# A change to a kernel

A Trainium2 kernel in raw Bass. Each change is traced through the code before it is run; then its result is given, and at the end why.

## The inputs

From the reference program:

~~~python
D_MODEL = 1024
BATCH = 1
SEQ = 512
DEPTH = 2
N_A_LAYERS = DEPTH // 2
N_B_LAYERS = DEPTH - N_A_LAYERS
CONV_WIDTH = 31
D_FF = 2816
FFN_CONV_WIDTH = 3
N_HEADS = 8
HEAD_DIM = 64
V_DIM = 2 * HEAD_DIM
Q_BLOCK = 128
EPS = 1e-6
NEG_INF = -1e30
kernel_name = "yoco_conformer_diffattn_convffn"
_drawn_inputs = setup_inputs
def setup_inputs(seed: int = 0) -> dict:
    key = jax.random.key(seed)
    ks = iter(jax.random.split(key, 40))
    def nrm(shape, scale):
        return jax.random.normal(next(ks), shape, jnp.float32) * scale
    def gain(shape):
        return 1.0 + 0.05 * jax.random.normal(next(ks), shape, jnp.float32)
    na, nbl, d = N_A_LAYERS, N_B_LAYERS, D_MODEL
    qk_width = N_HEADS * 2 * HEAD_DIM
    v_width = N_HEADS * V_DIM
    return {
        "x": nrm((BATCH, SEQ, d), 1.0),
        "conv_norm_g": gain((na, d)),
        "conv_pw1_w": nrm((na, d, 2 * d), d ** -0.5),
        "conv_pw1_b": nrm((na, 2 * d), 0.02),
        "conv_dw_w": nrm((na, CONV_WIDTH, d), CONV_WIDTH ** -0.5),
        "conv_dw_b": nrm((na, d), 0.02),
        "conv_ln_g": gain((na, d)),
        "conv_ln_b": nrm((na, d), 0.02),
        "conv_pw2_w": nrm((na, d, d), d ** -0.5),
        "conv_pw2_b": nrm((na, d), 0.02),
        "kv_norm_g": gain((d,)),
        "w_k": nrm((d, qk_width), d ** -0.5),
        "w_v": nrm((d, v_width), d ** -0.5),
        "k_norm_g": gain((HEAD_DIM,)),
        "attn_norm_g": gain((nbl, d)),
        "w_q": nrm((nbl, d, qk_width), d ** -0.5),
        "q_norm_g": gain((nbl, HEAD_DIM)),
        "lambda_q1": nrm((nbl, HEAD_DIM), 0.1),
        "lambda_k1": nrm((nbl, HEAD_DIM), 0.1),
        "lambda_q2": nrm((nbl, HEAD_DIM), 0.1),
        "lambda_k2": nrm((nbl, HEAD_DIM), 0.1),
        "subln_g": gain((nbl, V_DIM)),
        "w_o": nrm((nbl, v_width, d), v_width ** -0.5),
        "ffn_norm_g": gain((DEPTH, d)),
        "ffn_w_in": nrm((DEPTH, d, 2 * D_FF), d ** -0.5),
        "ffn_dw_w": nrm((DEPTH, FFN_CONV_WIDTH, 2 * D_FF), FFN_CONV_WIDTH ** -0.5),
        "ffn_dw_b": nrm((DEPTH, 2 * D_FF), 0.02),
        "ffn_w_out": nrm((DEPTH, D_FF, d), D_FF ** -0.5),
    }
def setup_inputs(seed=0):
    import zlib
    import numpy as np
    out = dict(_drawn_inputs(seed))
    spreads = {}
    factors = {'conv_ln_b': 2.674,
     'k_norm_g': 3.409,
     'attn_norm_g': 3.393,
     'q_norm_g': 2.799,
     'lambda_k1': 4.885,
     'lambda_q2': 5.458,
     'lambda_k2': 8.0,
     'ffn_dw_b': 2.812}
    for name, (base, spread) in spreads.items():
        noise = np.random.default_rng([zlib.crc32(name.encode()), seed]).standard_normal(out[name].shape)
        drawn = base * np.exp(spread * noise) if base else spread * noise
        out[name] = __import__('jax').numpy.asarray(drawn.astype(out[name].dtype))
    for name, factor in factors.items():
        out[name] = (out[name] * factor).astype(out[name].dtype)
    return out
~~~

## The kernel

This version passes the check below. Parts that the changes do not touch are left out, as marked.

~~~python
import math
from contextlib import ExitStack, contextmanager
import numpy as np
import concourse.bass as bass
from concourse import mybir
F32 = mybir.dt.float32
F32R = mybir.dt.float32r
BF16 = mybir.dt.bfloat16
ALU = mybir.AluOpType
ACT = mybir.ActivationFunctionType
AX_X = mybir.AxisListType.X
P = 128
D = 1024
SEQ = 512
KT = D // P
TB = SEQ // P
TAPS = 31
# ... lines 18 to 20 left out
HEADS = 8
HD = 64
VD = 2 * HD
# ... lines 24 to 26 left out
RING = 2
SLOT = KT * 2 * P
TILE0 = 2
GROUPS = HEADS // 2
CHUNKS = [KT, KT, FT - 2 * KT]
DVE_TILES = [0, 1, 2]
PE_TILES = [3, 4, 5, 6, 7]
PHASES = 4
CH = P // PHASES
OFFSETS = (TAPS + PHASES - 2) // PHASES + 1
BAND_COLS = OFFSETS * P
BAND = (OFFSETS * PHASES + PHASES - 1) * CH
PHASE_SEQ = SEQ // PHASES
PHASE_COLS = PHASE_SEQ + OFFSETS - 1
BANDS = PHASES * len(PE_TILES)
FIRST_PARAMS = 3 * KT
WARM = 14
# ... lines 44 to 49 stand in the diff
    ("conv_norm_g", KT), ("pw1_b", 2 * KT), ("dw_w", KT * TAPS), ("dw_b", KT), ("ln_g", KT), ("ln_b", KT),
    ("pw2_b", KT), ("kv_norm_g", KT), ("attn_norm_g", KT), ("ffn_norm_g", 2 * KT), ("ffn_dw_w", 2 * 2 * FT * FTAPS),
    ("ffn_dw_b", 2 * 2 * FT), ("k_norm_g", 1), ("q_norm_g", 1), ("subln_g", 1),
]
PARAM_AT = {}
N_PARAMS = 0
for _name, _width in PARAM_WIDTHS:
    PARAM_AT[_name] = N_PARAMS
    N_PARAMS += _width
def unit_plan():
# ... lines 60 to 70 left out
    phase("kqv", GROUPS * 3)
# ... lines 72 to 79 left out
PLACE = {b: ORDER.index(b) for b in ORDER}
SET_OF = {b: n for n, blocks in enumerate(SETS) for b in blocks}
COLUMN = {3: 0, 2: 0, 0: 3 * P, 1: 0}
# ... lines 83 to 91 stand in the diff
HELD = 6
# ... lines 93 to 100 stand in the diff
LETTER = {"A": 0, "B": 1, "C": 2}
def attention_schedule(dense, step):
    for i in range(LEAD + 24 * GROUPS):
        dense(*(divmod(i, 24) if i < 24 * GROUPS else (GROUPS, i - 24 * GROUPS)))
        if i >= LEAD:
            h, slot = divmod(i - LEAD, 12)
            for name in SLOTS[slot]:
                if name not in LATE:
                    step(h, name)
# ... lines 110 to 117 stand in the diff
    def mark(self, instruction):
        instruction.then_inc(self.semaphore, 1)
        self.count += 1
# ... lines 121 to 125 left out
        before = self.base + self.count
# ... lines 127 to 131 left out
def trunk(nc, x_t, stream, params, lambdas, out_t):
    with ExitStack() as ctx:
        def sb(name, shape, dtype=F32):
            return ctx.enter_context(nc.sbuf_tensor(name, shape, dtype))
        def sem(name):
            return ctx.enter_context(nc.semaphore(name))
        HOME = 2048
        top = -(-nc.sbuf_base // HOME) * HOME
        def put(name, at, shape, dtype=F32):
            size = 2 if dtype == BF16 else 4
            end = at + -(-math.prod(shape[1:]) * size // 64) * 64
            return nc.alloc_sbuf_tensor_at(name, shape, dtype, offset=at)[(slice(None),) * len(shape)], end
        x, at = put("x", top, [P, KT, SEQ])
        xg_band, _ = put("xg_band", at, [P, XG_BANDS * BAND_COLS])
        xg_hi, at = put("xg_hi", at, [P, KT, SEQ], F32R)
        xg_lo, at = put("xg_lo", at, [P, KT, SEQ], F32R)
        w_raw, at = put("w_raw", at, [P, RING, SLOT])
        w_hi, at = put("w_hi", at, [P, RING, SLOT], F32R)
        w_lo, at = put("w_lo", at, [P, RING, SLOT], F32R)
        wo_hi = xg_hi.rearrange("p (j k) s -> p j (k s)", j=2)
        wo_lo = xg_lo.rearrange("p (j k) s -> p j (k s)", j=2)
        par, at = put("par", at, [P, N_PARAMS])
        ident, at = put("ident", at, [P, P])
        ones, at = put("ones", at, [P, P])
        ident16, at = put("ident16", at, [P, P], BF16)
        mask16, at = put("mask16", at, [P, P], BF16)
        small, at = put("small", at, [P, 128])
        conv_area = -(-at // HOME) * HOME
        at = conv_area
        act_hi, at = put("act_hi", at, [P, KT, SEQ], F32R)
        act_lo, area = put("act_lo", at, [P, KT, SEQ], F32R)
# ... lines 163 to 177 left out
        half = small[:, 56:57]
# ... lines 179 to 182 left out
        sq, at = put("sq", area, [P, 2, SEQ])
        sq_sum, at = put("sq_sum", at, [P, SEQ])
        rs, at = put("rs", at, [P, SEQ])
        ms, own_area = put("ms", at, [P, SEQ])
        UP = SEQ + FTAPS - 1
        ffn_u, at = put("ffn_u", own_area, [P, 4, UP])
        ffn_t, at = put("ffn_t", at, [P, 4, SEQ])
        CP = SEQ + TAPS - 1
        conv_u, at = put("conv_u", conv_area, [P, KT, CP])
        u2, at = put("u2", at, [P, BANDS, PHASE_COLS])
        assert at <= area
        conv_a, at = put("conv_a", own_area, [P, 2, SEQ])
# ... lines 195 to 207 stand in the diff
        kT_hi, at = put("kT_hi", at, [P, SEQ], F32R)
        kT_lo, at = put("kT_lo", at, [P, SEQ], F32R)
        qT_hi, at = put("qT_hi", at, [P, SEQ], F32R)
        qT_lo, at = put("qT_lo", at, [P, SEQ], F32R)
        dT_hi, at = put("dT_hi", at, [P, 10 * P], F32R)
        dT_lo, at = put("dT_lo", at, [P, 10 * P], F32R)
        prob, at = put("prob", at, [P, 2, 2, SEQ])
        o_sb, at = put("o_sb", at, [P, TB, VD])
        bank = [ctx.enter_context(nc.psum_tensor(f"bank{n}", [P, SEQ], F32)) for n in range(8)]
        CONV = (4, 5, 6)
        BIAS = 3
        VAR = 0
        band = nc.dram_tensor("band", (len(PE_TILES), P, BAND), F32, kind="Internal").ap()
# ... lines 221 to 226 stand in the diff
        x_in = [sem(f"x_in{n}") for n in range(KT)]
        w_in = [sem(f"w_in{n}") for n in range(RING)]
        w_first = sem("w_first")
# ... lines 230 to 236 left out
        const_ready = sem("const_ready")
# ... lines 238 to 257 left out
        c_g = sem("c_g")
        c_sig = sem("c_sig")
        c_u = sem("c_u")
# ... lines 261 to 268 stand in the diff
        band_used = sem("band_used")
        band_out = sem("band_out")
        u_split = sem("u_split")
# ... lines 272 to 290 left out
        turned_lo = sem("turned_lo")
        s_done = sem("s_done")
        m_done = sem("m_done")
        e_done = sem("e_done")
        d_done = sem("d_done")
        dt_done = sem("dt_done")
# ... lines 297 to 302 stand in the diff
        oT_done = sem("oT_done")
        oT_h = sem("oT_h")
# ... lines 305 to 309 left out
        def p(name, n=0, width=1):
            at = PARAM_AT[name] + n
            return par[:, bass.ds(at, width)]
# ... lines 313 to 334 left out
        def _(sp):
            sp.dma_start(par[:, 0:FIRST_PARAMS], params[:, 0:FIRST_PARAMS]).then_inc(par_in, 16)
            sp.dma_start(w_raw[:, 0, 0:SLOT // 2], stream[:, 0:SLOT // 2]).then_inc(w_first, 16)
            for k in range(KT):
                sp.dma_start(x[:, k, :], x_t[k * P:(k + 1) * P, :]).then_inc(x_in[k], 16)
                if k == 1:
                    sp.dma_start(w_raw[:, 0, SLOT // 2:SLOT], stream[:, SLOT // 2:SLOT]).then_inc(w_in[0], 16)
# ... lines 342 to 349 stand in the diff
                sp.wait_ge(band_set[tile], 16 * PHASES)
                for r in range(PHASES):
                    sp.dma_start(bass.AP(band_rows.tensor, (tile * PHASES * P + r * CH) * BAND_COLS,
# ... lines 353 to 388 stand in the diff
                if n == SB_BANDS:
                    sp.wait_ge(w_lo_done, KT)
                if n == SB_BANDS + RAW_BANDS:
                    sp.wait_ge(tiles, TILE0 + 2 * KT)
                load_band(n)
            n = HOMES
            while n < BANDS:
                if n % PHASES == 0:
                    sp.wait_ge(band_copied[n // PHASES], 16 * PHASES)
                sp.wait_ge(band_used, band_last(n) + 1)
                load_band(n)
                n += 1
                if n == HOMES + SB_BANDS:
                    for j in range(RING):
                        sp.wait_ge(band_used, SB_BANDS + 2 + j)
                        sp.dma_start(w_raw[:, j, :], stream[:, STARTS[KT + j]:STARTS[KT + j + 1]]).then_inc(w_in[j], 16)
            n = KT + RING
            while n < UNITS:
# ... lines 407 to 410 left out
                if n == FIRST["wo"]:
                    for u, pair in enumerate(WO_PAIRS):
                        sp.wait_ge(w_lo_done, n + u - RING + 1)
# ... lines 414 to 418 left out
                with sp.Fori(0, count // RING) as i:
                    for j in range(RING):
                        sp.wait_ge(w_lo_done, n + j - RING + 1 + RING * i)
# ... lines 422 to 425 left out
            for k in range(KT):
                sp.wait_ge(x_new, 3 * KT + k + 1)
                sp.dma_start(out_t[k * P:(k + 1) * P, :], x[:, k, :]).then_inc(out_s, 16)
            sp.wait_ge(out_s, 16 * KT)
        @block.gpsimd
        def _(pool):
            own = Own(pool, pool_own)
            own.mark(pool.memset(ident[:, :], 0.0))
# ... lines 434 to 436 left out
            pool.affine_select(out=ident[:, :], in_=ident[:, :], compare_op=ALU.not_equal, fill=1.0, base=0,
                               pattern=[[-1, P]], channel_multiplier=1).then_inc(const_ready, 1)
            pool.affine_select(out=ident16[:, :], in_=ident16[:, :], compare_op=ALU.not_equal, fill=1.0, base=0,
                               pattern=[[-1, P]], channel_multiplier=1).then_inc(const_ready, 1)
            pool.affine_select(out=mask16[:, :], in_=mask16[:, :], compare_op=ALU.is_ge, fill=NEG, base=0,
# ... lines 442 to 448 stand in the diff
                    pool.wait_ge(sq_done, at + k + 1)
                    if k == 0:
                        pool.tensor_copy(sq_sum, sq[:, k % 2, :]).then_inc(sq_added, 1)
                    else:
                        pool.wait_ge(sq_added, 2 + at + k)
                        pool.tensor_tensor(sq_sum, sq_sum, sq[:, k % 2, :], ALU.add).then_inc(sq_added, 1)
            def power(out, in_, shape):
                return pool.tensor_tensor(out, in_, half.broadcast_to(shape), ALU.pow)
            sum_squares("ffn0")
            sum_squares("kqv")
            def dense(g, q):
                if g == GROUPS or q % 2 == 0:
                    return
                q //= 2
                if q in (5, 8):
                    u = q // 8
                    pool.wait_ge(kq_summed, 2 * g + u + 1)
                    own.wait(own.mark(pool.tensor_scalar(kq_scale, stat, 1.0 / HD, EPS, ALU.mult, ALU.add)))
                    own.wait(own.mark(power(kq_scale, kq_scale, [P, 4 * TB])))
                    by_block = kq_scale.rearrange("p (b c) -> p b c", c=4)
                    pool.tensor_tensor(by_block, by_block, rs_t.rearrange("p (b c) -> p b c", c=1).broadcast_to([P, TB, 4]),
                                       ALU.mult).then_inc(kq_rooted, 1)
            def step(h, name):
                if name == "output":
                    pool.wait_ge(o_squared, h + 1)
                    own.wait(own.mark(pool.tensor_scalar(o_in, o_ms, 1.0 / VD, EPS, ALU.mult, ALU.add)))
                    own.wait(own.mark(power(o_in, o_in, [P, TB])))
                    pool.tensor_tensor(o_scale, o_in, inv[:, h % 2, :, 0], ALU.mult).then_inc(o_root, 1)
            attention_schedule(dense, step)
        @block.scalar
        def _(act):
# ... lines 480 to 487 left out
            def split_gained(n, parts):
# ... lines 489 to 492 left out
                for k in (2 * part + i for part in parts for i in range(2)):
                    cols = slice(k * 2 * P, (k + 1) * 2 * P)
# ... lines 495 to 632 left out
            def dense(g, q):
                if g == GROUPS:
                    if q == 0:
                        split_weights(FIRST["wo"] + 1, 1)
                    if q in (3, 4, 8, 9):
                        j, half = divmod((3, 4, 8, 9).index(q), 2)
                        n = FIRST["wo"] + RING + j
                        cols = slice(half * SLOT // 2, (half + 1) * SLOT // 2)
# ... lines 641 to 654 left out
                if n + 1 == FIRST["wo"]:
                    if q % 8 == 0:
                        act.sem_inc(w_hi_done, 3 * GROUPS)
# ... lines 658 to 664 left out
                if g == 0 and q == 1:
                    act.wait_ge(norm_mm, 3)
                    act.activation(rs_t_in, bank[NORM][:, 0:TB], ACT.Sqrt, bias=eps, scale=1.0 / D).then_inc(norm_ms, 1)
# ... lines 668 to 697 left out
            def step(h, name):
                if name == "turn K":
                    act.wait_ge(turned, 2 * h + 1)
                    act.activation(kT_hi[:, :], bank[7][:, :], ACT.Copy, scale=p("k_norm_g")).then_inc(turned_hi, 1)
                elif name == "turn Q":
# ... lines 703 to 711 stand in the diff
                    act.wait_ge(oT_done, h + 1)
                    act.activation(act_hi[:, h, :], bank[7][:, :], ACT.Copy, scale=gsub).then_inc(oT_h, 1)
                elif name.startswith("score"):
                    exps(h, LETTER[name[-1]])
                elif name.startswith("turn"):
                    d_hi(h, LETTER[name[-1]])
            attention_schedule(dense, step)
# ... lines 719 to 721 left out
        def _(dve):
# ... lines 723 to 727 left out
            def split_gained(n, parts):
                j = n % RING
                for k in (2 * part + i for part in parts for i in range(2)):
                    cols = slice(k * 2 * P, (k + 1) * 2 * P)
# ... lines 732 to 736 left out
            def xg_lo_tile(stage, k):
                scale = p(gains[stage][0], gains[stage][1] + k) if gains[stage] else 1.0
                dve.wait_ge(xg_hi_done, XG[stage] + k + 1)
                dve.scalar_tensor_tensor(out=xg_lo[:, k, :], in0=x[:, k, :], scalar=scale,
                                         in1=xg_hi[:, k, :].bitcast(F32), op0=ALU.mult, op1=sub).then_inc(xg_lo_done, 1)
            own.mark(dve.memset(ones[:, :], 1.0))
            own.mark(dve.memset(u2[:, :, PHASE_COLS - 1:PHASE_COLS], 0.0))
            dve.memset(conv_u[:, :, 0:TAPS - 1], 0.0).then_inc(pad_done, 2)
# ... lines 745 to 753 left out
            first_weights(w_first_hi, slice(0, SLOT // 2)).then_inc(w_first_lo, 1)
            dve.wait_ge(par_in, 16)
            def add_square(stage, k):
                at = SQ[stage]
                dve.wait_ge(sq_done, at + k + 1)
                if k == 1:
                    dve.tensor_tensor(sq_sum, sq[:, 0, :], sq[:, 1, :], ALU.add).then_inc(sq_added, 2)
                else:
                    dve.wait_ge(sq_added, 2 + at + k)
                    dve.tensor_tensor(sq_sum, sq_sum, sq[:, k % 2, :], ALU.add).then_inc(sq_added, 1)
            for k in range(KT):
                dve.wait_ge(x_in[k], 16)
                xg_lo_tile("conv", k)
                if k == 1:
                    first_weights(w_hi_done, slice(SLOT // 2, SLOT)).then_inc(w_lo_done, 1)
# ... lines 769 to 779 left out
            last = [None, None]
            def convolve(count):
                for n, t in taps[:count]:
                    m = DVE_TILES[n]
                    if t == TAPS:
                        own.wait(last[0])
                        own.wait(last[1])
                        last[1] = None
                        dve.tensor_tensor(conv_c[:, m, :], conv_c[:, m, :], conv_b, ALU.add).then_inc(c_done, 1)
# ... lines 789 to 792 left out
                    if t == 1:
# ... lines 794 to 796 left out
                        last[1] = own.mark(dve.tensor_scalar(conv_b, src, w, None, ALU.mult))
# ... lines 798 to 800 left out
                    else:
                        own.wait(last[which])
                    chain = conv_b if which else conv_c[:, m, :]
# ... lines 804 to 809 stand in the diff
                a = own.mark(dve.tensor_tensor(conv_a[:, 0, :], bank[2 * j][:, :], rs, ALU.mult))
                if m > 1:
                    convolve(4 if m < KT - 1 else 2)
                dve.wait_ge(tiles, TILE0 + 2 * m + 2)
                dve.tensor_tensor(conv_a[:, 1, :], bank[2 * j + 1][:, :], rs, ALU.mult).then_inc(c_g, 1)
# ... lines 815 to 818 left out
                own.wait(a)
                dve.wait_ge(c_sig, m + 1)
# ... lines 821 to 828 stand in the diff
            convolve(4)
            dve.tensor_reduce(dw_b_sum, p("dw_b", PE_TILES[0], len(PE_TILES)), AX_X, ALU.add).then_inc(bias_summed, 1)
            dve.wait_ge(lam_in_sem, 16)
            own.wait(own.mark(dve.tensor_tensor(lam_prod, lam_in[:, 0:2], lam_in[:, 2:4], ALU.mult)))
            dve.tensor_reduce(lam_sum, lam_prod, AX_X, ALU.add).then_inc(lam_summed, 1)
            own.mark(dve.tensor_scalar(gq8, p("q_norm_g"), HD ** -0.5, None, ALU.mult))
            own.mark(dve.tensor_scalar(gsub, p("subln_g"), 1.0 - LAM_INIT, None, ALU.mult))
# ... lines 836 to 838 left out
            own.mark(dve.tensor_scalar(dw_b_mean, bank[BIAS][:, 0:1], -1.0 / D, None, ALU.mult))
            dve.wait_ge(c_done, len(DVE_TILES))
            for n in range(KT - 2):
                if n:
                    dve.wait_ge(conv_summed, n)
                if n + 1 in PE_TILES:
                    dve.wait_ge(band_out, PHASES * (n + 2 - PE_TILES[0]))
                if n == len(DVE_TILES) + 1:
                    split_weights(KT + 1, 1)
                dve.tensor_tensor(sq_sum, sq_sum if n else conv_c[:, 0, :], conv_c[:, n + 1, :], ALU.add).then_inc(conv_summed, 1)
# ... lines 849 to 851 left out
            own.wait(own.mark(dve.tensor_scalar(neg_mean, bank[NORM][:, :], -1.0 / D, dw_b_mean, ALU.mult, ALU.add)))
# ... lines 853 to 863 left out
            for k in range(KT + 1):
                if k < KT:
                    dve.tensor_tensor(conv_c[:, k, :], conv_c[:, k, :], rs, ALU.mult).then_inc(y_n, 1)
# ... lines 867 to 917 left out
            def ffn(layer, next_stage):
# ... lines 919 to 922 left out
                for c, count in enumerate(CHUNKS):
# ... lines 924 to 926 left out
                    def unit(i, j, split=True):
                        n, f, t = n0 + j + 2 * i, f0 + j + 2 * i, t0 + j + 2 * i
                        for s in range(2):
# ... lines 930 to 933 left out
                            dve.tensor_tensor(u[:, FTAPS - 1:UP], bank[2 * j + s][:, :], rs, ALU.mult).then_inc(u_done, 1)
# ... lines 935 to 943 left out
                            dve.scalar_tensor_tensor(out=v, in0=u[:, 0:SEQ], scalar=p("ffn_dw_w", w), in1=v,
                                                     op0=ALU.mult, op1=ALU.add).then_inc(taps_done, 1)
                        dve.wait_ge(taps_done, 2 * f + 2)
                        dve.wait_ge(silu_done, f + 1)
                        dve.tensor_tensor(v, v, ffn_t[:, 2 * j, :], ALU.mult).then_inc(prod_done, 1)
                        dve.wait_ge(a_hi_done, KT + f + 1)
                        dve.tensor_tensor(act_lo[:, bass.ds(t - t0, 1), :], v.rearrange("p (a b) -> p a b", a=1),
                                          act_hi[:, bass.ds(t - t0, 1), :].bitcast(F32), sub).then_inc(a_lo_done, 1)
# ... lines 952 to 961 left out
            def dense(g, q):
                if g == GROUPS:
                    if q == 2:
                        split_weights(FIRST["wo"] + 1, 1)
                    if q in PART_ADDED:
                        tile = PART_ADDED[q]
                        dve.wait_ge(part_done, tile + 1)
                        dve.tensor_tensor(x[:, 4 + tile, :], bank[tile][:, :], x[:, 4 + tile, :], ALU.add).then_inc(part_added, 1)
                    if q in (6, 7, 11, 12):
                        j, half = divmod((6, 7, 11, 12).index(q), 2)
                        cols = slice(half * SLOT // 2, (half + 1) * SLOT // 2)
                        dve.wait_ge(w_hi_done, FIRST["wo"] + RING + j + 1)
# ... lines 974 to 981 stand in the diff
                    return
                n = FIRST["kqv"] + 3 * g + q // 8
# ... lines 984 to 986 left out
                elif 2 <= q % 8 < 6:
                    split_gained(n + 1, [q % 8 - 2])
                if q in (14, 19):
# ... lines 990 to 992 left out
                    for half in range(2):
# ... lines 994 to 1004 left out
                if part % 2 == 1:
# ... lines 1006 to 1009 left out
                    if u == 2:
                        dve.wait_ge(v_hi_s, 2 * g + part // 2 + 1)
                        for b in (part - 1, part):
                            of = bank[2 * (n % RING) + part // 2][:, (b % 2) * 2 * P:(b % 2 + 1) * 2 * P]
# ... lines 1014 to 1019 left out
                if q in (5, 8):
# ... lines 1021 to 1024 left out
                    dve.tensor_reduce(stat, kq_sq[:, :, :].rearrange("p b (c d) -> p (b c) d", c=4), AX_X,
                                      ALU.add).then_inc(kq_summed, 1)
            def d_lo(h, n):
# ... lines 1028 to 1032 left out
                got.then_inc(dT_l, 1)
            def maxima(h, n):
                for c in range(2):
                    dve.wait_ge(s_done, component(h, n, c))
                    for b in SETS[n]:
                        dve.tensor_reduce(neg_max[:, 2 * b + c:2 * b + c + 1],
                                          bank[4 + c][:, COLUMN[b]:COLUMN[b] + (b + 1) * P],
                                          AX_X, ALU.max, negate=True).then_inc(m_done, 1)
            def differ(h, n):
# ... lines 1042 to 1050 left out
                own.wait(own.mark(dve.scalar_tensor_tensor(out=ratio[:, rows], in0=inv[:, h % 2, rows, 1], scalar=neg_lam,
                                                           in1=total[:, rows, 0], op0=ALU.mult, op1=ALU.mult)))
                for b in SETS[n]:
                    w = slice(COLUMN[b], COLUMN[b] + (b + 1) * P)
                    dve.scalar_tensor_tensor(out=prob[:, n % 2, 0, w], in0=prob[:, n % 2, 1, w],
                                             scalar=ratio[:, b:b + 1], in1=prob[:, n % 2, 0, w],
                                             op0=ALU.mult, op1=ALU.add).then_inc(d_done, 1)
            def step(h, name):
                if name == "turn K":
                    dve.wait_ge(turned_hi, 2 * h + 1)
                    dve.scalar_tensor_tensor(out=kT_lo[:, :], in0=bank[7][:, :], scalar=p("k_norm_g"),
                                             in1=kT_hi[:, :].bitcast(F32), op0=ALU.mult, op1=sub).then_inc(turned_lo, 1)
                elif name == "turn Q":
# ... lines 1064 to 1072 stand in the diff
                    dve.wait_ge(oT_h, h + 1)
                    dve.scalar_tensor_tensor(out=act_lo[:, h, :], in0=bank[7][:, :], scalar=gsub,
                                             in1=act_hi[:, h, :].bitcast(F32), op0=ALU.mult, op1=sub).then_inc(oT_l, 1)
                elif name == "score A":
                    maxima(h, 0)
                elif name == "score B":
                    differ(h, 0)
                    maxima(h, 1)
                elif name == "turn A":
# ... lines 1082 to 1094 left out
        def _(pe):
# ... lines 1096 to 1129 left out
            def square_add(k):
                pe.wait_ge(sq_done, SQ["ffn1"] + k + 1)
                pe.matmul(bank[NORM][:, :], ones[:, :], sq[:, k % 2, :], start=(k == 0), stop=(k == KT - 1),
                          skip_group_check=True).then_inc(norm_mm if k == KT - 1 else sq_added, 1)
# ... lines 1134 to 1151 left out
            for n in range(BANDS):
# ... lines 1153 to 1162 left out
                if n == 5:
                    pe.wait_ge(bias_summed, 1)
                    pe.wait_ge(banks_free, RING + KT)
                    pe.matmul(bank[BIAS][:, 0:1], ones[:, :], dw_b_sum, start=True, stop=True,
                              skip_group_check=True).then_inc(bias_mm, 1)
# ... lines 1168 to 1199 left out
            def dense(g, q):
                if g == GROUPS:
                    for kind, tile, k in FILL.get(q, []):
                        pe.wait_ge(oT_l, k + 1)
                        if kind == "part":
                            if k == 0 and tile % 2 == 0:
                                begin(FIRST["wo"] + tile // 2)
                            got = passes(bank[tile][:, :], tile // 2, tile % 2, k, act_hi, act_lo, 0, PART - 1)
                            if k == PART - 1:
                                got.then_inc(part_done, 1)
                        elif kind == "held":
                            if k == 0:
                                pe.wait_ge(part_added, tile + 1)
                                pe.wait_ge(w_lo_done, FIRST["wo"] + RING + tile // 2 + 1)
                            passes(bank[tile][:, :], tile // 2, tile % 2, k, act_hi, act_lo, 0, KT - 1, wo_hi, wo_lo)
                        else:
                            if (tile, k) == (0, PART):
                                pe.wait_ge(e_done, 8 * HEADS)
                            passes(bank[WO_LAST[tile]][:, :], tile // 2, tile % 2, k, act_hi, act_lo, PART, KT - 1)
                    return
                at = FIRST_PIECES[q] if g == 0 and q < 4 else q
                u, b = divmod(at // 2, 4)
                n = FIRST["kqv"] + 3 * g + u
                j = n % RING
                if q % 8 == 0:
                    begin(n)
                out = bank[2 * j + b // 2][:, (b % 2) * 2 * P:(b % 2 + 1) * 2 * P]
                for k in range(at % 2 * 4, at % 2 * 4 + 4):
                    if g == 0 and at < 2:
                        xg_ready("kqv")(k)
                    for s, (v, w) in enumerate(((xg_hi, w_hi), (xg_hi, w_lo), (xg_lo, w_hi))):
                        got = pe.matmul(out, v[:, k, b * P:(b + 1) * P], w[:, j, k * 2 * P:(k + 1) * 2 * P],
                                        start=(k == 0 and s == 0 and (g, at) != (0, 2)), stop=(k == KT - 1 and s == 2),
                                        skip_group_check=True)
                if q % 4 == 3:
                    got.then_inc(tiles, 1)
                if g == 0 and q == 2:
                    pe.wait_ge(sq_added, 2 + 3 * KT)
                    for t in range(TB):
                        last = pe.matmul(bank[NORM][:, t:t + 1], sq_sum[:, t * P:(t + 1) * P], ones[:, 0:1],
                                         start=True, stop=True, skip_group_check=True)
                    last.then_inc(norm_mm, 1)
            def turn(h, n):
# ... lines 1243 to 1248 left out
            def scores(h, n):
# ... lines 1250 to 1253 left out
                for b in SETS[n]:
                    qs = slice(b * P, (b + 1) * P)
                    for s, (q, k) in enumerate(((qT_hi, kT_hi), (qT_hi, kT_lo), (qT_lo, kT_hi))):
                        for c in range(2):
                            rows = slice(c * HD, (c + 1) * HD)
                            pe.matmul(block(c, b), q[rows, qs], k[rows, 0:(b + 1) * P],
                                      start=(s == 0 and b == SETS[n][0]), stop=False, skip_group_check=True)
                for c in range(2):
# ... lines 1262 to 1267 stand in the diff
                if name == "turn K":
                    pe.wait_ge(kq_normed, 2 * g + 1)
                    if h >= 2:
                        pe.wait_ge(oT_l, h - 1)
                    for b in range(TB):
                        got = pe.transpose(bank[7][:, b * P:(b + 1) * P], k_sb[:, g % 2, b, cols], ident[:, :])
                    got.then_inc(turned, 1)
                elif name == "turn Q":
                    pe.wait_ge(kq_normed, 2 * g + 2)
                    if h:
                        pe.wait_ge(dT_l, 3 * h)
                    for b in range(TB):
# ... lines 1280 to 1294 stand in the diff
                        got = pe.transpose(bank[7][:, b * P:(b + 1) * P], o_sb[:, b, :], ident[:, :])
                    got.then_inc(oT_done, 1)
                elif name == "score A":
                    pe.wait_ge(turned_lo, 2 * h + 2)
                    scores(h, 0)
# ... lines 1300 to 1305 stand in the diff
                    turn(h, 1)
                elif name == "turn C":
                    pe.wait_ge(dT_l, 3 * h + 2)
                    turn(h, 2)
            attention_schedule(dense, step)
            pe.wait_ge(oT_l, HEADS)
            for tile in range(4):
                passes(bank[tile][:, :], tile // 2, tile % 2, KT - 1, act_hi, act_lo, 0, KT - 1, wo_hi, wo_lo).then_inc(tiles, 1)
            for m in range(3):
# ... lines 1315 to 1317 left out
                passes(bank[WO_LAST[m]][:, :], m // 2, m % 2, KT - 1, act_hi, act_lo, PART, KT - 1).then_inc(tiles, 1)
# ... lines 1319 to 1347 left out
def kernel(**inputs):
# ... lines 1349 to 1352 left out
    params = np.concatenate([
# ... lines 1354 to 1372 left out
    got = _run(nc, [arrays], core_ids=[0]).results[0]["out_t"]
    return np.ascontiguousarray(got.T).reshape(1, SEQ, D)
~~~

## The check

Each version is built for the chip and then run in the instruction-level simulator with its race detector on. The run must end, and the outputs must be finite and agree with the reference within bounds. A version can fail by a data race, a semaphore race, a deadlock, NaN or inf, wrong values, a read of memory that it has not written, or a refusal by the build. The simulator fills memory that was never written with NaN and refuses most reads of bytes that still belong to an earlier tile. The race detector takes semaphore waits and drains, with what follows from them, as order. Queue order serves between TensorE's matmuls and transposes, except in the row-tile case below; on another engine it does not order a compute instruction's write after an earlier compute instruction's read, whatever the distance. It also counts as data races, when nothing orders them, two engines on one PSUM bank and 32-partition quadrant, reads included; two matmuls from different row tiles of one tiling mode into one bank and quadrant; and two Pool instructions in which different Q7 cores both read or both write the same 16 partitions, the cores being counted from each operand's start partition. A wait on an engine's compute instruction covers its earlier compute instructions. Most reads of SBUF or PSUM bytes last written under another tensor's name are refused, padding included.

## Change 1, to the kernel above

~~~diff
--- before.py
+++ after.py
@@ -44,6 +44,8 @@
 RAW_BANDS = 3
 SB_BANDS = 3
 XG_BANDS = 7
+BAND_AT = (PHASES - 1) * CH
+Dblock = 3
 HOMES = SB_BANDS + RAW_BANDS + XG_BANDS
 AGAIN = [n for n in range(HOMES) if not SB_BANDS <= n < SB_BANDS + RAW_BANDS]
 PARAM_WIDTHS = [
@@ -83,9 +85,9 @@
 TRI = {b: b * (b + 1) // 2 * P for b in ORDER}
 def component(h, n, c):
     return 8 * h + 2 * PLACE[SETS[n][0]] + (c + 1) * len(SETS[n])
-SLOTS = [["turn K"], [], ["turn C"], ["turn Q"], ["output"], ["score A"], ["norm output"], ["score B"],
+SLOTS = [["turn K"], [], ["turn C"], ["turn Q"], ["output"], ["output end", "score A"], ["norm output"], ["score B"],
          [], ["turn A", "turn output"], ["score C"], ["turn B"]]
-LATE = ("turn C", "output", "norm output", "turn output")
+LATE = ("turn C", "output", "output end", "norm output", "turn output")
 LEAD = 20
 WO_PAIRS = [2, 3, 0, 1]
 PART = 5
@@ -93,8 +95,8 @@
 FILL = {q: [("part",) + divmod(n, PART) for n in (2 * q, 2 * q + 1)] for q in range(10)}
 for n in range(4 * HELD):
     FILL.setdefault(10 + 10 * n // (4 * HELD), []).append(("held",) + divmod(n, HELD))
-FILL.update({LEAD + 1: [("held", 0, 6), ("held", 1, 6)], LEAD + 2: [("held", 2, 6), ("held", 3, 6)],
-             LEAD + 3: [("last", m, k) for m in range(3) for k in (PART, PART + 1)]})
+ENDING = [("held", m, HELD) for m in range(4)] + [("last", m, k) for m in range(3) for k in (PART, PART + 1)]
+FILL.update({LEAD: ENDING[0:2], LEAD + 1: ENDING[2:3], LEAD + 3: ENDING[3:7], LEAD + 5: ENDING[7:10]})
 SQUARE_AT = {0: 4, 2: 5, 4: 6, 5: 7}
 FIRST_PIECES = [0, 2, 1, 3]
 PART_ADDED = {3: 0, 5: 1, 8: 2, 10: 3}
@@ -110,8 +112,9 @@
                 elif h:
                     step(h - 1, name)
     for n, name in enumerate(LATE):
+        dense(GROUPS, LEAD + n)
         step(HEADS - 1, name)
-        dense(GROUPS, LEAD + n)
+    dense(GROUPS, LEAD + len(LATE))
 class Own:
     def __init__(self, engine, semaphore):
         self.engine, self.semaphore, self.base, self.count = engine, semaphore, 0, 0
@@ -195,13 +198,14 @@
         conv_b, at = put("conv_b", at, [P, SEQ])
         conv_c, at = put("conv_c", at, [P, KT, SEQ])
         ln_sq, at = put("ln_sq", at, [P, 2, SEQ])
-        band_sb, at = put("band_sb", at, [P, SB_BANDS * BAND_COLS])
-        zeros = band_sb[:, SB_BANDS * BAND_COLS - BAND:SB_BANDS * BAND_COLS]
+        band_sb, at = put("band_sb", at, [P, max(SB_BANDS * BAND_COLS, Dblock * BAND)])
+        dblock = band_sb[:, 0:Dblock * BAND].rearrange("p (n c) -> p n c", n=Dblock)
+        taken, at = put("taken", at, [P, CH])
         neg_mean = conv_a[:, 0, :]
         lam_in, at = put("lam_in", at, [P, 4, HD])
         lam_prod, at = put("lam_prod", at, [P, 2, HD])
-        v_hi, at = put("v_hi", area, [P, 2, TB, 2 * VD], F32R)
-        v_lo, at = put("v_lo", at, [P, 2, TB, 2 * VD], F32R)
+        v_both, at = put("v_both", area, [P, 2, 2, TB, 2 * VD], F32R)
+        v_hi, v_lo = v_both[:, 0], v_both[:, 1]
         k_sb, at = put("k_sb", at, [P, 2, TB, 2 * P])
         q_sb, at = put("q_sb", at, [P, 2, TB, 2 * P])
         kq_sq, at = put("kq_sq", at, [P, TB, 2 * P])
@@ -221,6 +225,7 @@
         band_rows = nc.dram_tensor("band_rows", (BANDS * P, BAND_COLS), F32, kind="Internal").ap()
         NORM = 7
         WO_LAST = (4, 5, 6, 2)
+        OUT = (7, 7, 6, 6)
         par_in = sem("par_in")
         par_rest = sem("par_rest")
         lam_in_sem = sem("lam_in")
@@ -261,8 +266,9 @@
         pad_done = sem("pad_done")
         c_tap = sem("c_tap")
         c_done = sem("c_done")
-        zeros_set = sem("zeros_set")
-        band_zero = [sem(f"band_zero{n}") for n in range(len(PE_TILES))]
+        taken_set = sem("taken_set")
+        band_edges = sem("band_edges")
+        band_made = sem("band_made")
         band_set = [sem(f"band_set{n}") for n in range(len(PE_TILES))]
         band_copied = [sem(f"band_copied{n}") for n in range(len(PE_TILES))]
         band_in = [sem(f"band_in{n}") for n in range(HOMES)]
@@ -297,6 +303,7 @@
         dT_h = sem("dT_h")
         dT_l = sem("dT_l")
         o_done = sem("o_done")
+        o_added = sem("o_added")
         o_squared = sem("o_squared")
         o_root = sem("o_root")
         o_normed = sem("o_normed")
@@ -342,8 +349,10 @@
             sp.dma_start(w_raw[:, 1, :], stream[:, STARTS[1]:STARTS[2]]).then_inc(w_in[1], 16)
             sp.dma_start(par[:, FIRST_PARAMS:N_PARAMS], params[:, FIRST_PARAMS:N_PARAMS]).then_inc(par_rest, 16)
             sp.dma_start(lam_in, lambdas).then_inc(lam_in_sem, 16)
-            def fill(tile):
-                sp.dma_start(bass.AP(band.tensor, tile * P * BAND, [[BAND, P], [1, BAND]]), zeros).then_inc(band_zero[tile], 16)
+            def store_band(tile):
+                sp.wait_ge(band_made, tile + 1)
+                sp.dma_start(bass.AP(band.tensor, tile * P * BAND, [[BAND, P], [1, BAND]]), dblock[:, tile % Dblock, :]
+                             ).then_inc(band_set[tile], 16)
             def load_band(n):
                 sp.dma_start(band_home(n), band_rows[n * P:(n + 1) * P, :]).then_inc(band_in[band_slot(n)], 16)
             def copy_bands(tile):
@@ -353,36 +362,25 @@
                                          [[BAND_COLS, CH], [P * BAND_COLS, PHASES], [1, BAND_COLS]]),
                                  bass.AP(band.tensor, tile * P * BAND + r * CH, [[BAND, CH], [CH * BAND, PHASES], [1, BAND_COLS]])
                                  ).then_inc(band_copied[tile], 16)
-            def scatter(tile):
-                sp.wait_ge(band_zero[tile], 16)
-                for g in range(PHASES):
-                    sp.dma_start(bass.AP(band.tensor, (tile * PHASES + g) * CH * BAND + (PHASES - 1) * CH,
-                                         [[BAND + 1, CH], [CH, TAPS]]),
-                                 bass.AP(params.tensor, g * CH * N_PARAMS + PARAM_AT["dw_w"] + PE_TILES[tile] * TAPS,
-                                         [[N_PARAMS, CH], [1, TAPS]]),
-                                 allow_slow_non_contiguous=True).then_inc(band_set[tile], 16)
-            sp.wait_ge(zeros_set, 1)
             def load_unit(n):
                 sp.wait_ge(w_lo_done, n - RING + 1)
                 sp.dma_start(w_raw[:, n % RING, :], stream[:, STARTS[n]:STARTS[n + 1]]).then_inc(w_in[n % RING], 16)
             load_unit(2)
-            for tile in range(len(PE_TILES)):
-                fill(tile)
             load_unit(3)
-            scatter(0)
             load_unit(4)
-            scatter(1)
+            store_band(0)
+            store_band(1)
+            copy_bands(0)
             load_unit(5)
-            scatter(2)
-            copy_bands(0)
-            scatter(3)
+            copy_bands(1)
+            store_band(2)
+            store_band(3)
+            copy_bands(2)
+            copy_bands(3)
             load_unit(6)
-            copy_bands(1)
-            scatter(4)
-            copy_bands(2)
+            store_band(4)
+            copy_bands(4)
             load_unit(7)
-            copy_bands(3)
-            copy_bands(4)
             for n in range(HOMES):
                 if n % PHASES == 0:
                     sp.wait_ge(band_copied[n // PHASES], 16 * PHASES)
@@ -442,7 +440,8 @@
                                pattern=[[-1, P]], channel_multiplier=1).then_inc(const_ready, 1)
             pool.memset(half[:, :], -0.5).then_inc(const_ready, 1)
             pool.wait_ge(const_ready, 4)
-            pool.memset(zeros, 0.0).then_inc(zeros_set, 1)
+            pool.memset(dblock[:, :, 0:BAND_AT], 0.0).then_inc(band_edges, 1)
+            pool.memset(dblock[:, :, BAND_AT + TAPS * CH:BAND], 0.0).then_inc(band_edges, 1)
             def sum_squares(stage):
                 at = SQ[stage]
                 for k in range(KT):
@@ -703,9 +702,9 @@
                     act.wait_ge(turned, 2 * h + 2)
                     act.activation(qT_hi[:, :], bank[6][:, :], ACT.Copy, scale=gq8).then_inc(turned_hi, 1)
                 elif name == "output":
-                    act.wait_ge(o_done, h + 1)
                     for b in range(TB):
-                        got = act.activation(o_sb[:, b, :], bank[7][:, b * VD:(b + 1) * VD], ACT.Square,
+                        act.wait_ge(o_added, 2 * h + b // 2 + 1)
+                        got = act.activation(bank[OUT[b]][:, b % 2 * 2 * VD:b % 2 * 2 * VD + VD], o_sb[:, b, :], ACT.Square,
                                              scale=inv[:, h % 2, b, 0:1], accum_out=o_ms[:, b:b + 1])
                     got.then_inc(o_squared, 1)
                 elif name == "turn output":
@@ -804,6 +803,15 @@
                     last[which] = own.mark(dve.scalar_tensor_tensor(out=chain, in0=src, scalar=w, in1=chain,
                                                                     op0=ALU.mult, op1=ALU.add))
                 del taps[:count]
+            def make_band(tile):
+                dve.wait_ge(taken_set, 1)
+                dve.wait_ge(band_edges, 2)
+                if tile >= Dblock:
+                    dve.wait_ge(band_set[tile - Dblock], 16)
+                dve.tensor_tensor(dblock[:, tile % Dblock, BAND_AT:BAND_AT + TAPS * CH].rearrange("p (t c) -> p t c", c=CH),
+                                  p("dw_w", PE_TILES[tile] * TAPS, TAPS).rearrange("p (t c) -> p t c", c=1).broadcast_to([P, TAPS, CH]),
+                                  taken.rearrange("p (t c) -> p t c", t=1).broadcast_to([P, TAPS, CH]),
+                                  ALU.mult).then_inc(band_made, 1)
             for m in range(KT):
                 j = m % RING
                 dve.wait_ge(tiles, TILE0 + 2 * m + 1)
@@ -821,8 +829,12 @@
                 dve.sem_inc(banks_free, 1)
                 if m == 0:
                     dve.wait_ge(par_rest, 16)
+                    dve.wait_ge(const_ready, 4)
+                    dve.tensor_reduce(taken, ident.rearrange("p (b c) -> p c b", c=CH), AX_X, ALU.add).then_inc(taken_set, 1)
                 dve.scalar_tensor_tensor(out=conv_u[:, m, TAPS - 1:CP], in0=conv_a[:, 0, :], scalar=p("pw1_b", m),
                                          in1=conv_a[:, 1, :], op0=ALU.add, op1=ALU.mult).then_inc(c_u, 1)
+                for tile in {0: (0, 1), 1: (2, 3), 2: (4,)}.get(m, ()):
+                    make_band(tile)
                 convolve(4)
                 if 0 < m < KT - 2:
                     split_weights(m + 2, j)
@@ -974,8 +986,8 @@
                         got = dve.tensor_tensor(wo_lo[:, j, cols], w_raw[:, j, cols], wo_hi[:, j, cols].bitcast(F32), sub)
                         if half == 1:
                             got.then_inc(w_lo_done, 1)
-                    if q in (16, 20):
-                        j = (16, 20).index(q)
+                    if q in (16, 21):
+                        j = (16, 21).index(q)
                         cols = slice(0, PART * 2 * P)
                         dve.wait_ge(w_hi_first, j + 1)
                         own.mark(dve.tensor_tensor(w_lo[:, j, cols], w_raw[:, j, cols], w_hi[:, j, cols].bitcast(F32), sub))
@@ -1064,9 +1076,15 @@
                     dve.wait_ge(turned_hi, 2 * h + 2)
                     dve.scalar_tensor_tensor(out=qT_lo[:, :], in0=bank[6][:, :], scalar=gq8,
                                              in1=qT_hi[:, :].bitcast(F32), op0=ALU.mult, op1=sub).then_inc(turned_lo, 1)
+                elif name == "output":
+                    for half in range(2):
+                        dve.wait_ge(o_done, 2 * h + half + 1)
+                        both = bank[OUT[2 * half]][:, :].rearrange("p (b s d) -> p b d s", s=2, d=VD)
+                        dve.tensor_reduce(o_sb[:, 2 * half:2 * half + 2, :], both, AX_X, ALU.add).then_inc(o_added, 1)
                 elif name == "norm output":
                     dve.wait_ge(o_root, h + 1)
-                    dve.tensor_tensor(o_sb[:, :, :], bank[7][:, :].rearrange("p (b d) -> p b d", d=VD),
+                    dve.wait_ge(o_added, 2 * h + 2)
+                    dve.tensor_tensor(o_sb[:, :, :], o_sb[:, :, :],
                                       o_scale.rearrange("p (b d) -> p b d", d=1).broadcast_to([P, TB, VD]),
                                       ALU.mult).then_inc(o_normed, 1)
                 elif name == "turn output":
@@ -1262,6 +1280,20 @@
                     for b in SETS[n]:
                         pe.matmul(block(c, b)[:, b * P:(b + 1) * P], ident16[:, :], mask16[:, :], start=False, stop=True,
                                   skip_group_check=True).then_inc(s_done, 1)
+            def product(h, half):
+                g, r = divmod(h, 2)
+                cols = slice(r * P, (r + 1) * P)
+                pe.wait_ge(dT_l, 3 * h + 3)
+                pe.wait_ge(turned_lo, min(2 * h + 3 + half, 2 * HEADS))
+                for b in (2 * half, 2 * half + 1):
+                    of = bank[OUT[b]][:, b % 2 * 2 * VD:(b % 2 + 1) * 2 * VD].rearrange("p (s d) -> p s d", s=2)
+                    for k in range(b + 1):
+                        at = TRI[b] + k * P
+                        pe.matmul(of, dT_hi[:, at:at + P], v_both[:, :, g % 2, k, cols], start=(k == 0), stop=(k == b),
+                                  skip_group_check=True)
+                        got = pe.matmul(of[:, 0, :], dT_lo[:, at:at + P], v_hi[:, g % 2, k, cols], start=False,
+                                        stop=(k == b), skip_group_check=True)
+                got.then_inc(o_done, 1)
             def step(h, name):
                 g, r = divmod(h, 2)
                 cols = slice(r * P, (r + 1) * P)
@@ -1280,15 +1312,9 @@
                         got = pe.transpose(bank[6][:, b * P:(b + 1) * P], q_sb[:, g % 2, b, cols], ident[:, :])
                     got.then_inc(turned, 1)
                 elif name == "output":
-                    pe.wait_ge(dT_l, 3 * h + 3)
-                    pe.wait_ge(turned_lo, min(2 * h + 3, 2 * HEADS))
-                    for b in range(TB):
-                        for k in range(b + 1):
-                            at = TRI[b] + k * P
-                            for n, (d, v) in enumerate(((dT_hi, v_hi), (dT_hi, v_lo), (dT_lo, v_hi))):
-                                got = pe.matmul(bank[7][:, b * VD:(b + 1) * VD], d[:, at:at + P], v[:, g % 2, k, cols],
-                                                start=(k == 0 and n == 0), stop=(k == b and n == 2), skip_group_check=True)
-                    got.then_inc(o_done, 1)
+                    product(h, 0)
+                elif name == "output end":
+                    product(h, 1)
                 elif name == "turn output":
                     pe.wait_ge(o_normed, h + 1)
                     for b in range(TB):
@@ -1300,6 +1326,8 @@
                 elif name.startswith("score"):
                     scores(h, LETTER[name[-1]])
                 elif name == "turn A":
+                    if h:
+                        pe.wait_ge(o_squared, h)
                     turn(h, 0)
                 elif name == "turn B":
                     pe.wait_ge(dT_l, 3 * h + 1)
~~~

### Trace

1. Hunks in order.
   - Constants: `BAND_AT` = 96 and `Dblock` = 3.
   - `SLOTS` and `LATE` gain "output end"; `FILL` is respread; the tail calls `dense` before each `step`.
   - SBUF: `band_sb` grows, `dblock` views it, `taken` is new, and `v_both` replaces `v_hi`/`v_lo`.
   - PSUM: `OUT = (7, 7, 6, 6)`.
   - Semaphores: `taken_set`, `band_edges`, `band_made` and `o_added` arrive; `zeros_set` and `band_zero` go.
   - SP: `store_band` replaces `fill` and `scatter`, and the calls are reordered.
   - Pool: edge memsets.
   - ACT: the squares read `o_sb` and write banks 7 and 6.
   - DVE: `make_band`, `taken`, split at q 21, the "output" reduce, and the norm in place.
   - PE: `product` in two halves, and a wait before "turn A".

2. Sizes. `OFFSETS` = 33 // 4 + 1 = 9, `BAND_COLS` = 1152, `BAND` = 39 * 32 = 1248. `band_sb` goes from 3456 to 3744 floats (+1152 B) and `taken` adds 128 B. From `own_area` the conv buffers take 4096 + 2048 + 16384 + 4096 + 14976 + 128 + 1024 + 512 = 43264 B. The printed attention buffers from `area` take 16384 + 8192 + 8192 + 4096 + 8192 + 10240 + 8192 + 2048 = 65536 B, and `own_area` lies 10240 B past `area`. The attention side reaches further, so this growth does not set the top of memory.

3. Band contents. The old scatter put tap t of partition p at row p, column 96 + p % 32 + 32t. `taken` reduces `ident` viewed as "p (b c) -> p c b" with c = 32, giving 1 where c = p % 32. `make_band` writes tap[t] * taken[c] at 96 + 32t + c. The columns 96..1087 match, and the memsets cover 0..95 and 1088..1247. Values are right.

4. Are the inputs of `make_band` ready? `par_rest` is waited for at m == 0, before the first call. `const_ready` >= 4 covers `ident`; `taken_set` >= 1 covers `taken`; `band_edges` >= 2 covers both memsets. The two memsets start at partition 0, so each Q7 core keeps its own partitions, and their columns are disjoint. No gap here.

5. Slot reuse. Tile 3 rewrites slot 0 and tile 4 slot 1. `dve.wait_ge(band_set[tile - Dblock], 16)` asks for 16, which one DMA supplies on completion. The store's read is finished at that count, so the rewrite is ordered.

6. Now SP's use of `band_set`. `store_band(tile)` issues one `sp.dma_start(...)` with `.then_inc(band_set[tile], 16)`. The removed `scatter` issued `PHASES` = 4 DMAs, each adding 16, for 64. Who consumes it? `copy_bands(tile)` opens with `sp.wait_ge(band_set[tile], 16 * PHASES)`, which is 64. Was that line edited? One hunk covers old lines 342 to 349, ending at `def copy_bands(tile):`; the next starts at old line 353, inside the DMA's argument list. Old lines 350 to 352, the wait, the `for r` and the DMA's head, lie between the hunks. The offsets agree: the first ends at new line 358, and old 353 becomes new 362, which leaves exactly three unchanged lines. The wait still asks for 64.

7. Can anything else raise `band_set[0]`? `scatter` was the only other incrementer printed and is gone; `store_band(0)` is called once. The value reaches 16 and stays.

8. SP by hand: `load_unit(2)`, `load_unit(3)`, `load_unit(4)`, `store_band(0)` (`band_made` >= 1), `store_band(1)` (`band_made` >= 2), `copy_bands(0)`. `band_made` 1 and 2 come from DVE at m = 0. `load_unit(4)` waits for `w_lo_done` >= 3. Units 0 and 1 give 2, and `split_weights(m + 2, j)` at m = 1 needs unit 3; unit 2's split lies outside the printed lines. If SP passes that, it stops at `copy_bands(0)` with 16 against 64.

9. Consequences. `load_unit(5)` and every later load sit behind that wait on SP's queue, as do `load_band` and the final output DMAs. `store_band(2)` is behind it too, so `band_set[2]` never rises. DVE at m = 1 makes tiles 2 and 3 and at m = 2 tile 4, using the stores of tiles 0 and 1, so it goes on until it lacks `w_in` for unit 5. Nothing it does raises `band_set`. The hang is permanent.

10. Is there an earlier fault? `load_band` into `band_sb` sits after all five `copy_bands`, so it never overwrites a `dblock` slot being stored. In the first three units there is no other new access.

11. The attention part, briefly. `product` for b = 0 writes bank 7 columns 0..255, b = 1 writes 256..511, and b = 2, 3 do likewise in bank 6. Each block finishes before the next `start=True` clears the bank's written bits, so no sum is lost. Each matmul output is at most 256 columns in one bank.

12. Banks against readers. DVE waits for `o_done` 2h + 1 before reading bank 7 while PE goes on in bank 6. ACT writes bank 7 after `o_added` 2h + 1 and bank 6 after 2h + 2. "turn A" then waits for `o_squared`; "turn output" waits for `o_normed`, which follows it. `last` for bank 6 comes at q = 25, after "turn output" of head 7. The engines stay apart.

13. DVE's "output" in slot 4 needs `o_done` 2h + 2 from PE's slot 5. PE's `dense` between them is at q = 1 or 13, with no `begin` at a multiple of 8; on the last pass FILL[13] asks only for `oT_l` >= 4. That wait resolves. ACT's producer of `w_hi_first` for the moved split at q = 21 is left out, so its placement cannot be followed.

14. Weighing. The attention rewrite holds on the printed lines. The certain fault is a count mismatch: one 16-count store feeds a wait for 64. It depends on no timing and is met in the conv phase, well before attention. The forecast is a hang, with SP stuck in `copy_bands(0)`.

Verdict before the run: it deadlocks (chance of passing: 3 in 100).

### Result

The version deadlocked.

~~~text
DeadlockException: Deadlock detected!
simulate(): machine quiescent with 8 timeline(s) still parked — deadlock:
  The program has branches, so an instruction said to be still to come may never run.
  Core 0: SP is stuck at I-120 (DMACopy, kernel.py:361): band_set0 (Sem151) is 16 and must be >= 64. Everything found on this core that adds to it has run; SP I-116 (DMACopy, kernel.py:354) is the last in program order.
  Core 0: PE is stuck at I-5262 (EventSemaphore, just before kernel.py:1118): w_lo_done (Sem118) is 5 and must be >= 6. DVE I-2596 (TensorTensor, kernel.py:726) would add 1, but DVE is stuck at it; 62 more instructions would add to it.
  Core 0: PL is stuck at I-374 (TensorCopy, kernel.py:450): sq_done (Sem130) is 8 and must be >= 9. ACT I-860 (Activation, kernel.py:502) would add 1, but comes 215 instructions after I-587, where ACT is stuck; 23 more instructions would add to it.
  Core 0: DVE is stuck at I-2596 (TensorTensor, kernel.py:726): w_hi_done (Sem116) is 5 and must be >= 6. ACT I-588 (Activation, kernel.py:486) would add 1, but comes 1 instruction after I-587, where ACT is stuck; 47 more instructions would add to it.
  Core 0: ACT is stuck at I-587 (EventSemaphore, just before kernel.py:486): w_in1 (Sem112) is 32 and must be >= 48. SP I-125 (DMACopy, kernel.py:367) would add 16, but comes 4 instructions after I-120, where SP is stuck; 9 more instructions would add to it.
~~~

## Trying a fix

Step 6 found it: `band_set0` is 16 and must be >= 64 because the single store at kernel.py:354 (I-116) feeds the unedited wait for `16 * PHASES` before I-120. The stuck `w_in1`, `w_lo_done`, `w_hi_done` and `sq_done` waits follow from SP.

~~~diff
--- before.py
+++ after.py
@@ -357,5 +357,5 @@
                 sp.dma_start(band_home(n), band_rows[n * P:(n + 1) * P, :]).then_inc(band_in[band_slot(n)], 16)
             def copy_bands(tile):
-                sp.wait_ge(band_set[tile], 16 * PHASES)
+                sp.wait_ge(band_set[tile], 16)
                 for r in range(PHASES):
                     sp.dma_start(bass.AP(band_rows.tensor, (tile * PHASES * P + r * CH) * BAND_COLS,
~~~

One store per tile supplies 16, the full completion count, so the new wait still covers the whole band before the copies read it. All five tiles use this line; `band_copied` rightly keeps 64 for its four DMAs. The risk is a fault the hang hid in attention, above all the left-out ACT producer of `w_hi_first` for the split at q 21. The printed waits otherwise hold, so a pass is likely. Chance of passing: 88 in 100.

The patched version passed the check.

The run confirms that a wait for 16 on `band_set` lets the version end with right values under this check; the patched version was not run on a chip. It cures the fault and gives up no overlap and no part of the change. No other printed wait needs mending. The forecast's risk about the left-out producer of `w_hi_first` did not show.

## Why change 1 failed

A wait must be within the sum of the increments that can reach it; the code and the message give this rule. Before the change, the four DMAs of `scatter` supplied what `copy_bands` asked for. The Trainium skill, "DMA: Bandwidth & Descriptors", says that only the full 16 means a DMA's data has landed, so the repaired wait still orders the copies after the store. A chip would hang too (not run): no instruction there adds the missing 48.

The trace in hindsight. Steps 6 and 7 decided it, and both hold. Step 9 is slightly false: DVE "goes on until it lacks `w_in` for unit 5". By the message, DVE is stuck on `w_hi_done`, 5 against 6; it is ACT that lacks `w_in1`. The forecast of a hang is unaffected. The sizes in step 2, the columns in step 3 and the slot numbers in step 13 recount correctly. Step 8 left unit 2's split open because its lines are left out; `w_lo_done` at 5 settles that SP got past `load_unit(4)`. Step 13 left the producer of `w_hi_first` open; the patched version, which keeps the split at q 21, completes. Its pass also clears the attention part under this check.

To carry over. When a change merges several DMAs into one, or removes a block that raised a semaphore, sum the increments left on it and compare them with every wait on it, including waits in unchanged lines between the hunks.
